# A change to a kernel

A Trainium2 kernel in raw Bass. Each change is traced through the code before it is run; then its result is given, and at the end why.

## The inputs

From the reference program:

~~~python
D_MODEL = 1024
BATCH = 1
SEQ = 256
DEPTH = 2
GRID_W = 64
N_MIXERS = 2
NA_HEADS = 16
NA_HEAD_DIM = D_MODEL // NA_HEADS
NA_KH = 8
NA_KW = 16
DA_HEADS = 8
DA_HEAD_DIM = D_MODEL // (2 * DA_HEADS)
Q_BLOCK = 128
T5_BUCKETS = 32
T5_MAX_DIST = 128
D_FF = 2816
CONV_WIDTH = 3
PLE_DIM = 256
N_NORMS = 5
N_A_LAYERS = (DEPTH + 1) // 2
N_B_LAYERS = DEPTH // 2
EPS = 1e-6
DEPTH_2 = 1
HG_HEADS = 4
HG_KDIM = 128
HG_VDIM = 128
HG_FDIM = HG_HEADS * HG_KDIM
HG_WIDTH = HG_HEADS * HG_VDIM
CHUNK = 64
MLA_HEADS = 4
Q_LORA = 256
KV_LORA = 128
NOPE_DIM = 128
ROPE_DIM = 64
V_DIM = 128
QK_DIM = NOPE_DIM + ROPE_DIM
MLA_WIDTH = MLA_HEADS * V_DIM
QBLOCK = 128
ROPE_THETA = 10000.0
MIX_WIDTH = HG_WIDTH + MLA_WIDTH
IN_SIZES = (HG_FDIM, HG_FDIM, HG_WIDTH, HG_WIDTH, Q_LORA, KV_LORA, ROPE_DIM)
IN_WIDTH = sum(IN_SIZES)
_drawn_inputs = setup_inputs
def setup_inputs(seed=0):
    out = dict(first_inputs(seed))
    for name, value in second_inputs(seed + 1).items():
        if name != "x":
            out[name + "_2"] = value
    return out
def setup_inputs(seed=0):
    import zlib
    import numpy as np
    out = dict(_drawn_inputs(seed))
    spreads = {}
    factors = {'ffn_conv_b': 3.507,
     'ln_ffn1_2': 8.0,
     'ln_mix_2': 6.291,
     'hg_out_norm_2': 26.36,
     'q_a_norm_2': 8.0,
     'kv_a_norm_2': 24.4,
     'ln_ffn2_2': 27.742,
     'ln_ple_2': 64.0,
     'ln_final_2': 8.238,
     'p_2': 3.441,
     'w_ple_gate_2': 5.162,
     'w_ple_proj_2': 3.444}
    for name, (base, spread) in spreads.items():
        noise = np.random.default_rng([zlib.crc32(name.encode()), seed]).standard_normal(out[name].shape)
        drawn = base * np.exp(spread * noise) if base else spread * noise
        out[name] = __import__('jax').numpy.asarray(drawn.astype(out[name].dtype))
    for name, factor in factors.items():
        out[name] = (out[name] * factor).astype(out[name].dtype)
    return out
~~~

## The kernel

This version passes the check below. Parts that the changes do not touch are left out, as marked.

~~~python
from contextlib import ExitStack
import math
import numpy as np
import concourse.bass as bass
from concourse import mybir
ALU = mybir.AluOpType
ACT = mybir.ActivationFunctionType
F32 = mybir.dt.float32
F32R = mybir.dt.float32r
I32 = mybir.dt.int32
AX = mybir.AxisListType
P = 128
S = 256
T = S // P
D = 1024
KT = D // P
BANK = 512
F = 2816
FT = F // P
FB = 256
STEPS = F // FB
EPS = 1e-6
# ... lines 23 to 26 left out
WORK = 4
NA_HEADS, NA_DIM = 16, 64
NA_ROWS, NA_W, RPB_H, RPB_W = 4, 64, 15, 31
# ... lines 30 to 56 left out
def plan(w):
    slabs = []
    G = {}
    H = {}
    B = {}
    count = {"g": 0, "h": 0, "used": 0, "down": 0, "acc": 0, "x": 0}
    ev = []
    E = {}
    cols = [0, 0]
    X = {}
    ACC = {}
    def stage(name, groups, parts=0):
        G[name] = count["g"]
        count["g"] += groups
        count["h"] += parts
        H[name] = count["h"]
    def add(src, k, n, key):
        if key == "used":
            count["used"] += 1
            key = ("used", count["used"])
        slabs.append((src, k, n, key))
    def t_slab(mat, c0, g):
        add(mat[:, c0:c0 + 256].rearrange("(k p) n -> p k n", p=P), KT, 256, ("bank", g))
    def n_slab(mat, kh, c0, n, key):
        add(mat[kh * 512:(kh + 1) * 512, c0:c0 + n].rearrange("(k p) n -> p k n", p=P), 4, n, key)
    def acc_slabs(mat, ph):
# ... lines 83 to 87 left out
        else:
            for i, key in enumerate(("used", ("acc", a + 3), "used", ("acc", a + 4))):
                n_slab(mat, i % 2, (i // 2) * 512, 512, key)
    def norm_stage(ph, t):
        if PHASES[ph] != "ple":
# ... lines 93 to 108 stand in the diff
            stage(f"pp{ph}", 4)
        norm_stage(ph, 0)
        if ph == 0:
            stage("vec", 1)
        B[ph] = len(slabs)
        if kind in ("na", "da"):
# ... lines 115 to 143 left out
            for n in range(HALVES):
                stage(f"c{ph}.{n}", 1)
                if n % 2:
                    i = n // 2
                    t_slab(mat, i % 2 * D + 256 * (i // 2), G[f"c{ph}.{n}"])
                attention_stages(gap(ph, n))
            attention_stages(tail(ph))
            B[f"wo{ph}"] = len(slabs)
# ... lines 152 to 161 stand in the diff
                a, a0, b, b0, c = w["w1_gate_2"][0], 0, w["w1_up_2"][0], 0, w["w1_down_2"][0]
# ... lines 163 to 172 stand in the diff
            pr = w["ple_w_proj"][layer] if ph < 6 else w["w_ple_proj_2"][0]
            ga = w["ple_w_gate"][layer] if ph < 6 else w["w_ple_gate_2"][0]
            norm_stage(ph, 1)
            add(pr.rearrange("(k p) n -> p k n", p=P), 2, D, ("bank", G[f"pp{ph}"] + 3))
            acc_slabs(ga, ph)
        else:
# ... lines 179 to 213 left out
            stage("omla", 2, 2)
            stage("ho", 2)
            stage("om", 2, 2)
            B["wo7"] = len(slabs)
# ... lines 218 to 224 stand in the diff
    n_slabs = len(slabs)
    ctx = ExitStack()
    with ctx:
        def sb(name, shape, dt=F32):
            return ctx.enter_context(nc.sbuf_tensor(name, shape, dt))
        def sem(name):
            return ctx.enter_context(nc.semaphore(name))
        acc = ctx.enter_context(nc.psum_tensor("acc", [P, 4, BANK], F32))
        work = ctx.enter_context(nc.psum_tensor("work", [P, WORK, BANK], F32))
        raw = sb("raw", [P, RAW, SLAB])
        w_hi = sb("w_hi", [P, RING, SLAB], F32R)
        w_lo = sb("w_lo", [P, RING, SLAB], F32R)
# ... lines 237 to 244 stand in the diff
        ident = sb("ident", [P, P])
        causal = sb("causal", [P, 384])
        vecT = sb("vecT", [P, N_VEC])
        convT = sb("convT", [P, 2, N_CONV])
        ssq = sb("ssq", [P, n_cols])
        ms = sb("ms", [P, n_cols])
        rstd = sb("rstd", [P, n_cols])
# ... lines 252 to 263 left out
        def z(a, b, shape=None, parts=P):
            v = Z[0:parts, a:b]
            if shape is None:
                return v
            names = "abcd"[:len(shape)]
            return v.rearrange(f"p ({' '.join(names)}) -> p {' '.join(names)}",
                               **{n: s for n, s in zip(names[1:], shape[1:])})
        qT, kT, vtok = z(0, 2048, (KT, S)), z(2048, 4096, (KT, S)), z(4096, 6144, (T, D))
        bias = z(6144, 9216, (8, 384))
# ... lines 273 to 278 stand in the diff
        qr, kr = z(4736, 5760, (4, S), ROPE), z(5760, 6016, None, ROPE)
        vm = z(6016, 7040, (T, 512))
# ... lines 281 to 287 left out
        U = sb("U", [P, P])
        vrow, crow = z(2048, 2176), z(2176, 2432, (2, P))
# ... lines 290 to 295 stand in the diff
        hi_done, lo_done = sem("hi_done"), sem("lo_done")
        used, down_done, acc_full = sem("slab_used"), sem("down_done"), sem("acc_full")
        gate_full, gate_ready = sem("gate_full"), sem("gate_ready")
        bank_full = [sem(f"bank_full{i}") for i in range(WORK)]
        bank_free = [sem(f"bank_free{i}") for i in range(WORK)]
        x_loaded = [sem(f"x_loaded{i}") for i in range(T)]
        taps_loaded = sem("taps_loaded")
        rows_loaded, late_rows_loaded, ident_ready, freq_ready = sem("rows_loaded"), sem("late_rows_loaded"), sem("ident_ready"), sem("freq_ready")
        lam_loaded, lam_sum, lam_exp = sem("lam_loaded"), sem("lam_sum"), sem("lam_exp")
        pos_loaded, rot_ready, trig_ready = sem("pos_loaded"), sem("rot_ready"), sem("trig_ready")
        t5_loaded, eb_stored = sem("t5_loaded"), sem("eb_stored")
        bias_dma, consts_ready = sem("bias_dma"), sem("consts_ready")
        rpb_loaded, wmask_ready, table_ready = sem("rpb_loaded"), sem("wmask_ready"), sem("table_ready")
        gb_loaded = sem("gb_loaded")
        prow_loaded = sem("prow_loaded")
        sq_done, rstd_done = sem("sq_done"), sem("rstd_done")
        xn_ready, x_ready = sem("xn_ready"), sem("x_ready")
        part_hi, part_ready = sem("part_hi"), sem("part_ready")
# ... lines 314 to 319 stand in the diff
        f_sig, f_ready, lg_ready, kin_ready = sem("f_sig"), sem("f_ready"), sem("lg_ready"), sem("kin_ready")
        dec_in, dec_done, qk_ready, mask_ready = sem("dec_in"), sem("dec_done"), sem("qk_ready"), sem("mask_ready")
        out_ready, stored = sem("out_ready"), sem("stored")
        dve_chain, pool_chain = sem("dve_chain"), sem("pool_chain")
        sems = {"used": used, "down": down_done, "acc": acc_full, "gate": gate_full}
        def full(eng, g):
            eng.wait_ge(bank_full[g % WORK], g // WORK + 1)
        def evacuated(eng, g):
            eng.wait_ge(bank_free[g % WORK], g // WORK + 1)
        def open_bank(pe, g):
            if g >= WORK:
                evacuated(pe, g - WORK)
            return work[:, g % WORK, :]
        def released(eng, n):
            key, value = slabs[n][3]
            if key == "bank":
                full(eng, value)
# ... lines 337 to 343 stand in the diff
            return {0: 0, 3: 2 * NA_HEADS, 7: 2 * NA_HEADS + 4 * DA_HEADS}[ph]
        def last(ph, what, u):
# ... lines 346 to 355 left out
        def bank(g, a=None):
            v = work[:, g % WORK, :]
            return v if a is None else v.rearrange("p (a b) -> p a b", a=a)
# ... lines 359 to 364 left out
        def early_rows(eng):
            for (src, n), at in zip(rows[:7], starts[:7]):
                eng.dma_start(vrow[at:at + n, :], src.rearrange("(r p) -> r p", p=P)).then_inc(rows_loaded, 16)
        def late_rows(eng):
            for (src, n), at in zip(rows[7:], starts[7:]):
                eng.dma_start(vrow[at:at + n, :], src.rearrange("(r p) -> r p", p=P)).then_inc(late_rows_loaded, 16)
# ... lines 371 to 378 left out
        def _(sp):
            for t in range(T):
                sp.dma_start(x[:, t, :], w["x"][0, t * P:(t + 1) * P, :]).then_inc(x_loaded[t], 16)
            for n, (src, k, c, _) in enumerate(slabs):
                if n == RAW:
                    tap_rows(sp)
                if n >= RAW:
                    sp.wait_ge(lo_done, n - RAW + 1)
# ... lines 387 to 395 stand in the diff
            def link(ins):
                links[0] += 1
                ins.then_inc(pool_chain, 1)
                pool.wait_ge(pool_chain, links[0])
            def select(view, fill, steps, last):
                for i, (base, pattern, mult, op) in enumerate(steps):
# ... lines 402 to 405 left out
                    else:
                        link(ins)
            names, raised = list(E), [0]
# ... lines 409 to 417 stand in the diff
            def load_rpb(h0):
                for half in range(2):
                    src = bass.AP(w["na_rpb"].tensor, h0 * RPB_H * RPB_W + (4 + half) * RPB_W + 15 - 63,
# ... lines 421 to 444 left out
                   consts_ready)
            pool.wait_ge(table_ready, 4)
# ... lines 447 to 453 stand in the diff
                ins = pool.tensor_copy(ebr[:, 255 - hi + 1:255 - lo + 1], tT[:, b:b + 1].to_broadcast([8, hi - lo]))
                if b:
# ... lines 456 to 462 left out
            for ph in range(1, 10):
                powers(f"pre{ph}.1")
                if ph in (1, 4, 8):
                    src = w["p"][ph // 3, 0] if ph < 8 else w["p_2"][0, 0]
                    pool.dma_start(prow, src.rearrange("(t p) n -> p t n", p=P)).then_inc(prow_loaded, 16)
# ... lines 468 to 507 left out
        def _(act):
# ... lines 509 to 518 left out
            def square_sum(junk, v, col):
                act.activation(junk, v, ACT.Square, accum_out=ssq[:, col:col + 1]).then_inc(sq_done, 1)
# ... lines 521 to 526 left out
            def hT_part(g, t, q):
                part_hi_of(g, hT_hi[:, 4 * q:4 * q + 4, t * P:(t + 1) * P])
            def tile_parts(ph, t):
                if ph < 10:
# ... lines 531 to 548 stand in the diff
                feed(b + 6)
                pre(ph + 1, 0)
                tile_parts(ph + 1, 0)
# ... lines 552 to 557 left out
            def evac(g, dst, src, func=ACT.Copy):
                full(act, g)
                act.activation(dst, src, func).then_inc(bank_free[g % WORK], 1)
# ... lines 561 to 568 left out
            def weights_turned(ph, u):
                if ph == 0:
                    if 0 < u < 7:
                        full(act, G[f"V0.{u - 1}"])
                    for j in range(2):
                        dst = pts[:, j, :] if u < 7 else sc[:, j, :]
# ... lines 575 to 580 left out
            def head_squares(ph, u):
                g, c = G[f"V{ph}.{u}"], E[f"o{ph}.{u // 4}"][1]
                full(act, g)
                for a in range(2):
                    col = c + 2 * (u % 4) + 1 - a
                    act.activation(bank(g)[:, S + a * P:S + (a + 1) * P], bank(g)[:, a * P:(a + 1) * P], ACT.Square,
                                   accum_out=ssq[:, col:col + 1]).then_inc(sq_done, 1)
                o = xn[:, 1, u * P:(u + 1) * P]
                act.activation(bass.AP(o.tensor, o.offset, [o.ap[0], [-D, 2], [1, P]]), bank(g)[:, 0:S]
                               .rearrange("p (a b) -> p a b", a=2), ACT.Copy).then_inc(bank_free[g % WORK], 1)
            def output_parts(ph, q):
                dst = aux_hi if q == 0 else hT_hi[:, 4:8, :]
# ... lines 593 to 641 left out
            def attention7(base):
                g0, n = G["attm"], MLA_HEADS
                exps(7, 0, n, 0, 1)
                for u in range(n):
                    if u + 1 < n:
                        exps(7, u + 1, n, u + 1, 1)
                    g = g0 + 2 * u
                    if u >= 2:
                        full(act, g - 3)
# ... lines 651 to 657 stand in the diff
                    if c == FT - 1 and ple_next(ph):
                        part_hi_of(G[f"pT{ph + 1}"], aux_hi[:, 2:4, :])
                    if c % 2 == 0:
                        feed(b + 3 * j + 3)
                    if kind == "ffn":
# ... lines 663 to 675 stand in the diff
                nb = b + 3 * STEPS
                if ple_next(ph):
# ... lines 678 to 696 left out
            def gains(src, n):
                act.dma_start(gb[:, 0:n], bass.AP(src.tensor, src.offset, [[0, P], [1, n]])).then_inc(gb_loaded, 16)
            def mixer(b):
# ... lines 700 to 746 left out
                for i, m in enumerate(LEVELS[:-1]):
# ... lines 748 to 750 left out
                    src = bT.rearrange("p a (b h r) -> p (a b) h r", h=2, r=m)[:, :, 1, :] if m == 64 else dv[:, :, 1, :]
# ... lines 752 to 813 left out
        def _(dve):
            links, fed, parts = [0], [0], [0]
            def link(ins):
                links[0] += 1
                ins.then_inc(dve_chain, 1)
                dve.wait_ge(dve_chain, links[0])
# ... lines 820 to 827 left out
            def turned(jobs, gain, flip=()):
# ... lines 829 to 835 left out
                for i, (g, hi, lo_) in enumerate(jobs):
# ... lines 837 to 842 left out
                    src, dst = bank(g)[:, 0:n], h32[:, slot, 0:n]
# ... lines 844 to 855 left out
                    ins.then_inc(bank_free[g % WORK], 1)
# ... lines 857 to 867 left out
            def normed(ph, t):
                if f"n{ph}.{t}" in X:
                    i, c = E[f"pre{ph}.{t}"]
                    dve.wait_ge(rstd_done, i + 1)
                    for q in range(2):
                        half = slice(q * 512, (q + 1) * 512)
                        dve.tensor_scalar(xn[:, t, half], x[:, t, half], rstd[:, c:c + 1], None, ALU.mult)\
                            .then_inc(xn_ready, 1)
# ... lines 876 to 890 stand in the diff
                feed(b + 6)
                normed(ph + 1, 0)
# ... lines 893 to 899 left out
            def expand(u):
# ... lines 901 to 903 left out
                src = rpb[:, 2 * (u % 4) * 219:]
                dst = bias[:, 2 * (u % 2):2 * (u % 2) + 2, :]
                dve.tensor_tensor(dst.rearrange("p h (s c) -> p h s c", s=6),
                                  bass.AP(src.tensor, src.offset, [src.ap[0], [219, 2], [RPB_W, 6], [1, 64]]),
                                  bass.AP(wmask[:, :].tensor, wmask[:, :].offset,
                                          [wmask[:, :].ap[0], [0, 2], [0, 6], [1, 64]]), ALU.add).then_inc(table_ready, 1)
            def scores(ph, u):
# ... lines 911 to 923 left out
                dve.tensor_reduce(stat[:, u % 4, 0:4], sc[:, slot:slot + 2, :].rearrange("p s (a b) -> p (s a) b", a=2),
                                  AX.X, ALU.max, negate=True).then_inc(max_done, 1)
# ... lines 926 to 1006 left out
            def attention7(base):
                g0, n, u0, e0 = G["attm"], MLA_HEADS, units_before[7], exps_before(7)
                def scores7(u):
                    dve.wait_ge(s_full, u0 + u + 1)
                    dve.scalar_tensor_tensor(out=sc[:, u, :].rearrange("p (a b) -> p a b", a=2),
                                             in0=acc[:, u, :].rearrange("p (a b) -> p a b", a=2), scalar=QK ** -0.5,
                                             in1=window2(causal[:, :]), op0=ALU.mult, op1=ALU.add).then_inc(s_free, 1)
                    dve.wait_ge(s_free, u0 + u + 1)
                    dve.tensor_reduce(stat[:, u % 4, 0:2], sc[:, u, :].rearrange("p (a b) -> p a b", a=2),
                                      AX.X, ALU.max, negate=True).then_inc(max_done, 1)
                def output7(u):
# ... lines 1018 to 1025 left out
                    ins.then_inc(bank_free[g % WORK], 1)
                scores7(0)
                scores7(1)
                for u in range(n):
                    if u + 2 < n:
                        scores7(u + 2)
# ... lines 1032 to 1038 stand in the diff
                    g, j = up_bank(ph, c), c // 2
# ... lines 1040 to 1058 stand in the diff
                    dve.tensor_tensor(aux_lo[:, c % 2, :], hid32[:, c % 2, :], aux_hi[:, c % 2, :].bitcast(F32),
                                      ALU.subtract).then_inc(hid_ready, 1)
                    if c % 2 == 0 and c < FT - 2:
                        feed(b + 3 * j + 5)
                nb = b + 3 * STEPS
                if ple_next(ph):
                    feed(nb + 2)
                for t in range(T):
# ... lines 1067 to 1076 stand in the diff
                feed(nb + 5 if ple_next(ph) else nb + 2)
                tile_parts(ph + 1, 1)
            def mixer(b):
                feed(b + 4)
                for t in range(T):
                    i, c = E[f"ckv{t}"]
                    dve.wait_ge(rstd_done, i + 1)
                    g, cq = G[f"c{t}"], E[f"cq{t}"][1]
                    dve.tensor_scalar(cn[:, t, 0:QLORA], bank(g)[:, 0:QLORA], rstd[:, cq:cq + 1], None, ALU.mult)
                    dve.tensor_scalar(cn[:, t, QLORA:384], bank(g)[:, QLORA:384], rstd[:, c:c + 1], None, ALU.mult)\
                        .then_inc(bank_free[g % WORK], 1)
# ... lines 1088 to 1102 left out
                dve.tensor_tensor(x2, tmp[2], tmp[3], ALU.add).then_inc(rope_done, 1)
# ... lines 1104 to 1135 left out
                for i, m in enumerate(LEVELS[:-1]):
                    halves = dict(h=2, r=m)
# ... lines 1138 to 1173 left out
            def lambdas():
                dve.wait_ge(lam_loaded, 16)
                link(dve.tensor_tensor(lamp, lamr[:, :, 0, :], lamr[:, :, 1, :], ALU.mult))
                dve.tensor_reduce(lamc[:, 0:2], lamp, AX.X, ALU.add).then_inc(lam_sum, 1)
            def rotary():
# ... lines 1179 to 1193 left out
                src = flat
                for c in (c1, c2, c3):
                    link(dve.scalar_tensor_tensor(out=rot, in0=turns, scalar=-c, in1=src, op0=ALU.mult, op1=ALU.add))
                    src = rot
# ... lines 1198 to 1211 left out
            dve.tensor_copy(convT[:, :, :], bank(g)[:, 0:2 * N_CONV].rearrange("p (l c) -> p l c", l=2))\
                .then_inc(bank_free[g % WORK], 1)
            for ph, kind in enumerate(PHASES):
                b = B[ph]
                if kind in ("na", "da"):
# ... lines 1217 to 1219 left out
                    end_of_acc(ph, B[f"wo{ph}"], lambda t: post(ph, t))
                elif kind in ("ffn", "glu"):
                    ffn(ph, kind)
# ... lines 1223 to 1231 stand in the diff
                        for half in range(2):
# ... lines 1233 to 1247 stand in the diff
                pe.matmul(dst, stationary[0], moving[0], start=first, stop=False)
                pe.matmul(dst, stationary[0], moving[1], start=False, stop=False)
                return pe.matmul(dst, stationary[1], moving[0], start=False, stop=last)
            def slab(n):
                pe.wait_ge(lo_done, n + 1)
                k, c = slabs[n][1:3]
                return [r[:, n % RING, 0:k * c].rearrange("p (k n) -> p k n", k=k) for r in (w_hi, w_lo)]
            def both(pair, *at):
                return [v[at] for v in pair]
            hT, aux = (hT_hi, hT_lo), (aux_hi, aux_lo)
            every = slice(None)
            def cols(i, n=P):
                return slice(i * n, (i + 1) * n)
            def turn(g, blocks):
# ... lines 1262 to 1265 left out
                ins.then_inc(bank_full[g % WORK], 1)
            def columns(g, n):
                v, b = slab(n), open_bank(pe, g)
                for c in range(2):
                    for k in range(KT):
                        ins = product3(b[:, cols(c, S)], both(v, every, k, cols(c)), both(hT, every, k, every),
                                       k == 0, k == KT - 1)
                ins.then_inc(bank_full[g % WORK], 1)
            def turn_x(ph, t):
# ... lines 1275 to 1281 stand in the diff
                        pe.wait_ge(xn_ready, X[f"n{ph}.{t}"] - 1 + q)
                    g = G[f"n{ph}.{t}"] + q
                    b = open_bank(pe, g)
                    for i in range(4):
                        ins = pe.transpose(b[:, cols(i)], v[:, t, cols(4 * q + i)], ident[:, :])
                    ins.then_inc(bank_full[g % WORK], 1)
            def row_tile(banks, n, width, t, last, turn_at, ph):
                for i, b in enumerate(banks):
                    for kh in range(2):
# ... lines 1291 to 1299 left out
                        if kh == 1:
                            ins.then_inc(bank_full[b % WORK], 1)
                        elif last:
                            ins.then_inc(used, 1)
# ... lines 1304 to 1306 left out
            def turn_taps():
# ... lines 1308 to 1313 left out
                ins.then_inc(bank_full[g % WORK], 1)
            def rows(g, n, width, ph=None):
                for kh in range(2):
                    v = slab(n + kh)
                    for t in range(T):
# ... lines 1319 to 1324 left out
                        if kh == 1:
                            ins.then_inc(bank_full[(g + t) % WORK], 1)
                        elif t == 1:
                            ins.then_inc(used, 1)
# ... lines 1329 to 1373 left out
            def unit_values(ph, u):
                g = G[f"V{ph}.{u}"]
                b = open_bank(pe, g)
                for j in range(2 if ph == 0 else 1):
                    evacuated(pe, G[f"T{ph}.{u}"] + j)
                    if ph == 0:
                        wt, n, c0 = (pts if u < 7 else sc)[:, j, :], NA_DIM, (2 * u + j) * NA_DIM
                    else:
                        wt, n, c0 = pts[:, u % 2, :], P, u * P
# ... lines 1383 to 1394 left out
            def output_piece(ph, kh, t, half):
# ... lines 1396 to 1400 left out
                src, k0 = (aux, 0) if kh == 0 else (hT, 4)
# ... lines 1402 to 1404 left out
                if kh == 1:
                    ins.then_inc(acc_full, 1)
                elif t == 1:
                    ins.then_inc(used, 1)
# ... lines 1409 to 1427 left out
            def attention7():
                g0, n = G["attm"], MLA_HEADS
                def scores(u):
                    for a in range(2):
                        dst = acc[:, u, cols(a, S)]
# ... lines 1433 to 1437 left out
                for u in range(n):
# ... lines 1439 to 1445 left out
                    for a in range(2):
                        for k in range(T):
                            ins = pe.matmul(b[:, cols(a)], pts7[:, u % 2, cols(2 * k + a)], vm[:, k, cols(u)],
# ... lines 1449 to 1468 stand in the diff
                    for t in range(T):
# ... lines 1470 to 1477 stand in the diff
                        pe.wait_ge(prow_loaded, 16 * (ph // 3 + 1))
                        turn(G[f"pT{ph + 1}"], [prow[:, t, cols(k)] for k in range(2) for t in range(T)])
                    up(c)
                    down(c - 1)
                down(FT - 1)
                if ple_next(ph):
                    pe.wait_ge(part_ready, H[f"pT{ph + 1}"])
                    v = slab(B[ph + 1])
                    for i in range(4):
# ... lines 1487 to 1491 left out
                        ins.then_inc(bank_full[g % WORK], 1)
# ... lines 1493 to 1496 left out
            def mixer(b):
# ... lines 1498 to 1503 left out
                for t in range(T):
                    for i, (c0, c1) in enumerate(((0, 512), (512, 768))):
# ... lines 1506 to 1510 left out
                        ins.then_inc(bank_full[g % WORK], 1)
                v = slab(b + 3)
                for i in range(2):
# ... lines 1514 to 1518 left out
                    ins.then_inc(bank_full[g % WORK], 1)
# ... lines 1520 to 1654 left out
~~~

## The check

Each version is built for the chip and then run in the instruction-level simulator with its race detector on. The run must end, and the outputs must be finite and agree with the reference within bounds. A version can fail by a data race, a semaphore race, a deadlock, NaN or inf, wrong values, a read of memory that it has not written, or a refusal by the build. The simulator fills memory that was never written with NaN and refuses most reads of bytes that still belong to an earlier tile.

## Change 1, to the kernel above

~~~diff
--- before.py
+++ after.py
@@ -93,16 +93,16 @@
             count["x"] += 2
             X[f"n{ph}.{t}"] = count["x"]
         stage(f"n{ph}.{t}", 2, 2)
-    def event(name, n, scale, squares):
+    def event(name, n, scale, squares, halves=False):
         E[name] = (len(ev), cols[0])
-        cols[0] += n
+        cols[0] += 2 * n if halves else n
         cols[1] += squares
-        ev.append((n, scale, cols[1]))
+        ev.append((n, scale, cols[1], halves))
     def normalized(name):
         count["x"] += 1
         X[name] = count["x"]
     for t in range(T):
-        event(f"pre0.{t}", 1, 1.0 / D, 1)
+        event(f"pre0.{t}", 1, 1.0 / D, 2, True)
     for ph, kind in enumerate(PHASES):
         layer = ph // 3 if ph < 6 else 0
         if kind == "ple":
@@ -152,10 +152,10 @@
             acc_slabs(wo, ph)
         elif kind in ("ffn", "glu"):
             norm_stage(ph, 1)
-            stage(f"up{ph}", FT - 1)
+            stage(f"up{ph}", 2 * (FT - 1))
             if PHASES[ph + 1] == "ple":
                 stage(f"pT{ph + 1}", 1, 1)
-            stage(f"last_up{ph}", 1)
+            stage(f"last_up{ph}", 2)
             if kind == "ffn":
                 a, a0, b, b0, c = w["ffn_w_in"][layer], 0, w["ffn_w_in"][layer], F, w["ffn_w_out"][layer]
             elif ph == 6:
@@ -163,10 +163,11 @@
             else:
                 a, a0, b, b0, c = w["w2_gate_2"][0], 0, w["w2_up_2"][0], 0, w["w2_down_2"][0]
             B[f"down{ph}"] = count["down"]
+            B[f"tiles{ph}"] = (0, FT, 2 * FT, 3 * FT)[(1, 4, 6, 8).index(ph)]
             for j in range(STEPS):
-                add(a[:, a0 + j * FB:a0 + (j + 1) * FB].rearrange("(k p) n -> p k n", p=P), KT, FB, "used")
-                t_slab(b, b0 + j * FB, G[f"up{ph}"] + 2 * j + 1 if j < STEPS - 1 else G[f"last_up{ph}"])
-                count["down"] += 2
+                t_slab(a, a0 + j * FB, G[f"up{ph}"] + 4 * j + 2 if j < STEPS - 1 else G[f"last_up{ph}"])
+                t_slab(b, b0 + j * FB, G[f"up{ph}"] + 4 * j + 3 if j < STEPS - 1 else G[f"last_up{ph}"] + 1)
+                count["down"] += 2 if j < STEPS - 1 else 4
                 add(c[j * FB:(j + 1) * FB, :].rearrange("(k p) n -> p k n", p=P), 2, D,
                     ("down", count["down"]))
         elif kind == "ple":
@@ -218,7 +219,7 @@
             acc_slabs(w["w_out_2"][0], ph)
         for name in {"na": ("post0", "pre0", "post1", "pre1"), "da": ("post0", "pre0", "post1", "pre1"),
                      "ffn": ("post0", "post1", "pre0", "pre1")}.get(kind, ("pre0", "pre1")):
-            event(f"{name[:-1]}{ph if name[:4] == 'post' else ph + 1}.{name[-1]}", 1, 1.0 / D, 1)
+            event(f"{name[:-1]}{ph if name[:4] == 'post' else ph + 1}.{name[-1]}", 1, 1.0 / D, 2, True)
     return slabs, G, H, B, ev, E, X, ACC, cols[0]
 def two_blocks(nc, w, out):
     slabs, G, H, B, EV, E, X, ACC, n_cols = plan(w)
@@ -237,8 +238,8 @@
         x = sb("x", [P, T, D])
         xn = sb("xn", [P, T, D])
         h32 = sb("h32", [P, 2, BANK])
-        hT_hi = sb("hT_hi", [P, KT, S], F32R)
-        hT_lo = sb("hT_lo", [P, KT, S], F32R)
+        hT_both = sb("hT_both", [P, KT, 2, S], F32R)
+        hT_hi, hT_lo = hT_both[:, :, 0, :], hT_both[:, :, 1, :]
         aux_hi = sb("aux_hi", [P, 4, S], F32R)
         aux_lo = sb("aux_lo", [P, 4, S], F32R)
         gb = sb("gb", [P, D])
@@ -273,6 +274,7 @@
         rpb, sc, pts = z(7680, 9432), z(9432, 11480, (4, BANK)), z(11480, 12504, (2, BANK))
         pts7 = h32
         cbuf, glu, hid32 = z(0, 512, (2, S)), z(512, 1024, (2, S)), z(1024, 1536, (2, S))
+        gsum = z(1536, 2048, (2, S))
         pp, prow = z(2048, 4096, (T, D)), z(4096, 4608, (T, 256))
         cn, qtok = z(0, 768, (T, 384)), z(768, 2688, (T, 5 * QK))
         qn, kn = z(2688, 3712, (4, S)), z(3712, 4736, (4, S))
@@ -290,6 +292,7 @@
         lamr, lamp = z(2432, 2688, (2, 2, 64)), z(2688, 2816, (2, 64))
         invf, ang, rot, turns = z(2816, 2848), z(2848, 2976, (2, T, 32)), z(2976, 3104), z(3104, 3232)
         ebr = z(9216, 9728, None, 8)
+        junk = z(10240, 12288, (4, BANK))
         tT = sb("tT", [8, 32])
         eb_dram = nc.dram_tensor("eb", (8, 512), F32, kind="Internal").ap()
         landed = [sem(f"landed{i}") for i in range(RAW)]
@@ -314,6 +317,7 @@
         s_full, s_free, max_done = sem("s_full"), sem("s_free"), sem("max_done")
         exp_done, w_ready = sem("exp_done"), sem("w_ready")
         conv_done, act_done = sem("conv_done"), sem("act_done")
+        hid_done = sem("hid_done")
         hid_hi_done, hid_ready, sig_done = sem("hid_hi_done"), sem("hid_ready"), sem("sig_done")
         rope_done = sem("rope_done")
         lb_loaded, lb_max, lb_exp = sem("lb_loaded"), sem("lb_max"), sem("lb_exp")
@@ -337,7 +341,7 @@
             else:
                 eng.wait_ge(sems[key], value)
         def up_bank(ph, c):
-            return G[f"up{ph}"] + c if c < FT - 1 else G[f"last_up{ph}"]
+            return G[f"up{ph}"] + 2 * c if c < FT - 1 else G[f"last_up{ph}"]
         def ple_next(ph):
             return PHASES[ph + 1] == "ple"
         def exps_before(ph):
@@ -387,9 +391,11 @@
                 sp.dma_start(raw[:, n % RAW, 0:k * c].rearrange("p (k n) -> p k n", k=k), src)\
                     .then_inc(landed[n % RAW], 16)
             for t in range(T):
-                sp.wait_ge(out_ready, t + 1)
-                sp.dma_start(out[0, t * P:(t + 1) * P, :], xn[:, t, :]).then_inc(stored, 16)
-            sp.wait_ge(stored, 16 * T)
+                for q in range(2):
+                    half = slice(q * 512, (q + 1) * 512)
+                    sp.wait_ge(out_ready, 2 * t + q + 1)
+                    sp.dma_start(out[0, t * P:(t + 1) * P, half], xn[:, t, half]).then_inc(stored, 16)
+            sp.wait_ge(stored, 16 * 2 * T)
         @block.gpsimd
         def _(pool):
             links = [0]
@@ -409,9 +415,16 @@
             def powers(name):
                 while raised[0] <= names.index(name):
                     i, c = E[names[raised[0]]]
-                    n, scale, squares = EV[i]
-                    pool.wait_ge(sq_done, squares)
-                    link(pool.tensor_scalar(ms[:, c:c + n], ssq[:, c:c + n], scale, EPS, ALU.mult, ALU.add))
+                    n, scale, squares, halves = EV[i]
+                    if halves:
+                        pool.wait_ge(sq_done, squares - 1)
+                        link(pool.tensor_scalar(ms[:, c + 1:c + 2], ssq[:, c:c + 1], scale, EPS, ALU.mult, ALU.add))
+                        pool.wait_ge(sq_done, squares)
+                        link(pool.tensor_scalar(ms[:, c:c + 1], ssq[:, c + 1:c + 2], scale, ms[:, c + 1:c + 2],
+                                                ALU.mult, ALU.add))
+                    else:
+                        pool.wait_ge(sq_done, squares)
+                        link(pool.tensor_scalar(ms[:, c:c + n], ssq[:, c:c + n], scale, EPS, ALU.mult, ALU.add))
                     pool.tensor_tensor(rstd[:, c:c + n], ms[:, c:c + n], mhalf[:, 0:n], ALU.pow)\
                         .then_inc(rstd_done, 1)
                     raised[0] += 1
@@ -447,7 +460,7 @@
             load_rpb(8)
             powers("pre1.1")
             pool.wait_ge(t5_loaded, 16)
-            pool.wait_ge(x_ready, 2)
+            pool.wait_ge(x_ready, 4)
             link(pool.memset(ebr, 0.0))
             for b in range(16):
                 lo, hi = BUCKET_LO[b], BUCKET_LO[b + 1]
@@ -531,18 +544,20 @@
                     for q in range(2):
                         hT_part(G[f"n{ph}.{t}"] + q, t, q)
             def pre(ph, t):
-                if ph == 0:
-                    act.wait_ge(x_loaded[t], 16)
-                else:
-                    act.wait_ge(x_ready, 2 * (ph - 1) + t + 1)
-                square_sum(xn[:, t, :], x[:, t, :], E[f"pre{ph}.{t}"][1])
+                for q in range(2):
+                    if ph:
+                        act.wait_ge(x_ready, 4 * (ph - 1) + 2 * t + q + 1)
+                    elif q == 0:
+                        act.wait_ge(x_loaded[t], 16)
+                    half = slice(q * 512, (q + 1) * 512)
+                    square_sum(xn[:, t, half], x[:, t, half], E[f"pre{ph}.{t}"][1] + q)
             def post(ph, t):
-                if ph in ACC:
-                    act.wait_ge(acc_full, ACC[ph] + 2 * t + 2)
-                else:
-                    act.wait_ge(down_done, B[f"down{ph}"] + FT - 1 + t)
-                square_sum(xn[:, t, :].rearrange("p (a b) -> p a b", a=2), acc[:, 2 * t:2 * t + 2, :],
-                           E[f"post{ph}.{t}"][1])
+                for q in range(2):
+                    if ph in ACC:
+                        act.wait_ge(acc_full, ACC[ph] + 2 * t + q + 1)
+                    else:
+                        act.wait_ge(down_done, B[f"down{ph}"] + FT - 1 + 2 * t + q)
+                    square_sum(junk[:, 2 * t + q, :], acc[:, 2 * t + q, :], E[f"post{ph}.{t}"][1] + q)
             def end_of_acc(ph, b, finish):
                 feed(b + 5)
                 finish(0)
@@ -651,7 +666,7 @@
                     evac(g, pts7[:, u % 2, :].rearrange("p (a b) -> p a b", a=4), bank(g, 4))
                     feed(base + min(u + 1, 3))
             def ffn(ph, kind):
-                b, c0 = B[ph], B[f"down{ph}"]
+                b, c0, d0 = B[ph], B[f"tiles{ph}"], B[f"down{ph}"]
                 feed(b + 3)
                 for c in range(FT):
                     j, g = c // 2, up_bank(ph, c)
@@ -663,13 +678,13 @@
                         act.wait_ge(conv_done, c0 + c + 1)
                         act.activation(glu[:, c % 2, :], cbuf[:, c % 2, :], ACT.Gelu_apprx_tanh).then_inc(act_done, 1)
                     else:
-                        full(act, g)
-                        act.activation(glu[:, c % 2, :], bank(g)[:, 0:S], ACT.Silu).then_inc(act_done, 1)
+                        evacuated(act, g)
+                        act.activation(glu[:, c % 2, :], gsum[:, c % 2, :], ACT.Silu).then_inc(act_done, 1)
                     if c % 2 == 0:
                         feed(b + 3 * j + 4)
                     if c >= 2:
-                        act.wait_ge(down_done, c0 + c - 1)
-                    evacuated(act, g)
+                        act.wait_ge(down_done, d0 + c - 1)
+                    act.wait_ge(hid_done, c0 + c + 1)
                     act.activation(aux_hi[:, c % 2, :], hid32[:, c % 2, :], ACT.Copy).then_inc(hid_hi_done, 1)
                     if c % 2 == 0 and c < FT - 2:
                         feed(b + 3 * j + 5)
@@ -876,15 +891,18 @@
             def post(ph, t):
                 i, c = E[f"post{ph}.{t}"]
                 i_gain = {0: 0, 1: 1, 3: 2, 4: 3}[ph]
-                dve.wait_ge(rstd_done, i + 1)
                 if t == 0:
                     dve.wait_ge(gb_loaded, 16 * (i_gain + 1))
-                halves = "p (a b) -> p a b"
-                link(dve.scalar_tensor_tensor(out=xn[:, t, :].rearrange(halves, a=2), in0=acc[:, 2 * t:2 * t + 2, :],
-                                              scalar=rstd[:, c:c + 1],
-                                              in1=gb[:, :].rearrange(halves, a=2),
-                                              op0=ALU.mult, op1=ALU.mult))
-                dve.tensor_tensor(x[:, t, :], x[:, t, :], xn[:, t, :], ALU.add).then_inc(x_ready, 1)
+                for q in range(2):
+                    dve.wait_ge(sq_done, EV[i][2] - 1 + q)
+                    half = slice(q * 512, (q + 1) * 512)
+                    ins = dve.tensor_tensor(xn[:, t, half], acc[:, 2 * t + q, :], gb[:, half], ALU.mult)
+                link(ins)
+                dve.wait_ge(rstd_done, i + 1)
+                for q in range(2):
+                    half = slice(q * 512, (q + 1) * 512)
+                    dve.scalar_tensor_tensor(out=x[:, t, half], in0=xn[:, t, half], scalar=rstd[:, c:c + 1],
+                                             in1=x[:, t, half], op0=ALU.mult, op1=ALU.add).then_inc(x_ready, 1)
             def end_of_acc(ph, b, finish):
                 feed(b + 5)
                 finish(0)
@@ -1032,7 +1050,7 @@
                     output7(u)
                     feed(base + min(u + 1, 3))
             def ffn(ph, kind):
-                b, c0 = B[ph], B[f"down{ph}"]
+                b, c0, d0 = B[ph], B[f"tiles{ph}"], B[f"down{ph}"]
                 layer = ph // 3
                 feed(b + 3)
                 for c in range(FT):
@@ -1040,19 +1058,28 @@
                     if c == FT - 1 and ple_next(ph):
                         turned([(G[f"pT{ph + 1}"], aux_hi[:, 2:4, :], aux_lo[:, 2:4, :])], None)
                     full(dve, g)
+                    src, hid = gsum[:, c % 2, :], hid32[:, c % 2, :]
+                    dve.tensor_reduce(src, bank(g).rearrange("p (e s) -> p s e", e=2), AX.X, ALU.add)\
+                        .then_inc(bank_free[g % WORK], 1)
                     if kind == "ffn":
-                        src, dst = bank(g), cbuf[:, c % 2, :]
+                        evacuated(dve, g)
+                        dst = cbuf[:, c % 2, :]
                         tap = [convT[:, layer, k * FT + c:k * FT + c + 1] for k in range(4)]
-                        link(dve.tensor_scalar(dst, src[:, 0:S], tap[1], tap[3], ALU.mult, ALU.add))
+                        link(dve.tensor_scalar(dst, src, tap[1], tap[3], ALU.mult, ALU.add))
                         link(dve.scalar_tensor_tensor(out=dst[:, 1:S], in0=src[:, 0:S - 1], scalar=tap[0],
                                                       in1=dst[:, 1:S], op0=ALU.mult, op1=ALU.add))
                         dve.scalar_tensor_tensor(out=dst[:, 0:S - 1], in0=src[:, 1:S], scalar=tap[2],
                                                  in1=dst[:, 0:S - 1], op0=ALU.mult, op1=ALU.add).then_inc(conv_done, 1)
+                    if c >= 2:
+                        dve.wait_ge(hid_hi_done, c0 + c - 1)
+                    full(dve, g + 1)
+                    dve.tensor_reduce(hid, bank(g + 1).rearrange("p (e s) -> p s e", e=2), AX.X, ALU.add)\
+                        .then_inc(bank_free[(g + 1) % WORK], 1)
                     if c % 2 == 0:
                         feed(b + 3 * j + 3)
+                    evacuated(dve, g + 1)
                     dve.wait_ge(act_done, c0 + c + 1)
-                    dve.tensor_tensor(hid32[:, c % 2, :], glu[:, c % 2, :], bank(g)[:, S:2 * S], ALU.mult)\
-                        .then_inc(bank_free[g % WORK], 1)
+                    dve.tensor_tensor(hid, glu[:, c % 2, :], hid, ALU.mult).then_inc(hid_done, 1)
                     if c % 2 == 0:
                         feed(b + 3 * j + 4)
                     dve.wait_ge(hid_hi_done, c0 + c + 1)
@@ -1067,10 +1094,11 @@
                     if kind == "ffn":
                         post(ph, t)
                     else:
-                        dve.wait_ge(down_done, c0 + FT - 1 + t)
-                        xv = x[:, t, :].rearrange("p (a b) -> p a b", a=2)
-                        dve.scalar_tensor_tensor(out=xv, in0=acc[:, 2 * t:2 * t + 2, :], scalar=0.5, in1=xv,
-                                                 op0=ALU.mult, op1=ALU.add).then_inc(x_ready, 1)
+                        for q in range(2):
+                            dve.wait_ge(down_done, d0 + FT - 1 + 2 * t + q)
+                            xv = x[:, t, q * 512:(q + 1) * 512]
+                            dve.scalar_tensor_tensor(out=xv, in0=acc[:, 2 * t + q, :], scalar=0.5, in1=xv,
+                                                     op0=ALU.mult, op1=ALU.add).then_inc(x_ready, 1)
                 for t in range(T):
                     normed(ph + 1, t)
                 tile_parts(ph + 1, 0)
@@ -1223,9 +1251,10 @@
                 elif kind == "mix":
                     mixer(b)
                     def add(t):
-                        dve.wait_ge(acc_full, ACC[7] + 2 * t + 2)
-                        xv = x[:, t, :].rearrange("p (a b) -> p a b", a=2)
-                        dve.tensor_tensor(xv, acc[:, 2 * t:2 * t + 2, :], xv, ALU.add).then_inc(x_ready, 1)
+                        for q in range(2):
+                            dve.wait_ge(acc_full, ACC[7] + 2 * t + q + 1)
+                            xv = x[:, t, q * 512:(q + 1) * 512]
+                            dve.tensor_tensor(xv, acc[:, 2 * t + q, :], xv, ALU.add).then_inc(x_ready, 1)
                     end_of_acc(ph, B["wo7"], add)
                 else:
                     def add_gated(t):
@@ -1233,15 +1262,16 @@
                             c = slice(half * 512, (half + 1) * 512)
                             dve.wait_ge(sig_done, 4 * (ph // 3 - (ph == 9)) + 2 * t + half + 1)
                             link(dve.tensor_tensor(xn[:, t, c], xn[:, t, c], pp[:, t, c], ALU.mult))
-                            ins = dve.tensor_tensor(x[:, t, c], x[:, t, c], xn[:, t, c], ALU.add)
-                        ins.then_inc(x_ready, 1)
+                            dve.tensor_tensor(x[:, t, c], x[:, t, c], xn[:, t, c], ALU.add).then_inc(x_ready, 1)
                     end_of_acc(ph, b + 1, add_gated)
             for t in range(T):
                 i, c = E[f"pre10.{t}"]
                 dve.wait_ge(rstd_done, i + 1)
                 dve.wait_ge(gb_loaded, 16 * 6)
-                dve.scalar_tensor_tensor(out=xn[:, t, :], in0=x[:, t, :], scalar=rstd[:, c:c + 1], in1=gb[:, :],
-                                         op0=ALU.mult, op1=ALU.mult).then_inc(out_ready, 1)
+                for q in range(2):
+                    half = slice(q * 512, (q + 1) * 512)
+                    dve.scalar_tensor_tensor(out=xn[:, t, half], in0=x[:, t, half], scalar=rstd[:, c:c + 1],
+                                             in1=gb[:, half], op0=ALU.mult, op1=ALU.mult).then_inc(out_ready, 1)
         @block.tensor
         def _(pe):
             def product3(dst, stationary, moving, first, last):
@@ -1275,7 +1305,7 @@
                 if ph == 10:
                     return
                 if PHASES[ph] == "ple":
-                    pe.wait_ge(x_ready, 2 * (ph - 1) + t + 1)
+                    pe.wait_ge(x_ready, 4 * (ph - 1) + 2 * t + 2)
                 v = x if PHASES[ph] == "ple" else xn
                 for q in range(2):
                     if v is xn:
@@ -1449,20 +1479,19 @@
                                             start=k == 0, stop=k == 1)
                     ins.then_inc(bank_full[(g + 1) % WORK], 1)
             def ffn(ph):
-                b0, c0 = B[ph], B[f"down{ph}"]
+                b0, c0 = B[ph], B[f"tiles{ph}"]
                 def up(c):
                     g, n = up_bank(ph, c), b0 + 3 * (c // 2)
-                    b = open_bank(pe, g)
                     for i in range(2):
-                        v = slab(n + i)
+                        v, b = slab(n + i), open_bank(pe, g + i)
                         for k in range(KT):
                             if c == 0 and i == 0 and k % 4 == 0:
                                 pe.wait_ge(part_ready, H[f"n{ph}.1"] - 1 + k // 4)
-                            ins = product3(b[:, cols(i, S)], both(v, every, k, cols(c % 2)), both(hT, every, k, every),
-                                           k == 0, k == KT - 1)
-                        if i == 0 and c % 2:
-                            ins.then_inc(used, 1)
-                    ins.then_inc(bank_full[g % WORK], 1)
+                            pe.matmul(b.rearrange("p (e s) -> p e s", e=2), v[0][:, k, cols(c % 2)], hT_both[:, k, :, :],
+                                      start=k == 0, stop=False)
+                            ins = pe.matmul(b[:, 0:S], v[1][:, k, cols(c % 2)], hT_hi[:, k, :],
+                                            start=False, stop=k == KT - 1)
+                        ins.then_inc(bank_full[(g + i) % WORK], 1)
                 def down(c):
                     v = slab(b0 + 3 * (c // 2) + 2)
                     pe.wait_ge(hid_ready, c0 + c + 1)
@@ -1470,8 +1499,8 @@
                         for half in range(2):
                             ins = product3(acc[:, 2 * t + half, :], both(aux, every, c % 2, cols(t)),
                                            both(v, every, c % 2, cols(half, 512)), c == 0, c == FT - 1)
-                        if c == FT - 1 or (c < FT - 2 and t == 1):
-                            ins.then_inc(down_done, 1)
+                            if c == FT - 1 or (c < FT - 2 and t == 1 and half == 1):
+                                ins.then_inc(down_done, 1)
                 up(0)
                 for c in range(1, FT):
                     if c == FT - 1 and ple_next(ph):
~~~

### Trace

1. Hunks in order.
- `event`: `halves` gives two columns; tuples of four; pre/post events count 2 squares.
- `up{ph}` 42 groups, `last_up` 2; `B["tiles"]`; gate slab now `("bank", ...)`; down count 2 or 4.
- `hT_both` [P, 8, 2, 256]; `gsum` at Z 1536..2048; `junk` at Z 10240..12288; semaphore `hid_done`.
- `up_bank`, SP output DMAs, Pool `powers`, Pool `x_ready` 4.
- ACT `pre`, `post`, `ffn`; DVE `post`, `ffn`, adders, output; PE `turn_x`, `up`, `down`.

2. Columns and squares. An event at c has squares in ssq c and c+1. Pool writes ms[c+1] = ssq[c]·scale+EPS after `squares - 1`, links, then ms[c] = ssq[c+1]·scale + ms[c+1], links, then rstd[c]. ACT alone raises `sq_done`, on a strict FIFO queue, in event order: na post0, pre0, post1, pre1; ffn post0, post1, pre0, pre1. The sum is the old mean plus EPS. Readers use column c. Closed by the two `link`s.

3. `x_ready`. Each phase now gives 4: `post` 2 per tile, glu 2 per tile, mix `add` 2, `add_gated` 2. ACT `pre` at ph=1, t=0 waits 1 and 2; t=1 waits 3 and 4; at ph=10, t=1, 39 and 40 of 40. `turn_x` waits 4(ph-1)+2t+2, both halves. Pool's 4 is the end of phase 0. Other waits on it, if any, are in omitted lines.

4. Does anything still own `xn` when DVE `post` writes it early, before rstd? Each tensor_tensor follows `sq_done` for its half. That square followed `acc_full` or the final `down_done`, after the PE reads of xn and after older ACT writes. The link on the second tensor_tensor covers the first, since VectorE is FIFO. Then x takes xn·rstd + x, and `x_ready` for half q follows the read of xn half q; ACT's next `pre` overwrites exactly that half. Ordered.

5. PSUM banks in `post`. ACT reads `acc[:, 2t+q]`; DVE reads that bank only after its square has finished, while ACT may be on bank 2t+q+1. The Trainium skill's PSUM page makes two engines in one bank and quadrant a collision, reads included; these are different banks. The tensor_tensor has one PSUM input and gb from SBUF, legal.

6. Is `acc_full` in tile-then-half order? The slab keys are a+3 for the half-0 kh-1 slab and a+4 for half 1. Half 0 is last used third, so the order is t0h0, t0h1, t1h0, t1h1. ACC+2t+q+1 names the right bank.

7. `junk` overlies the tail of sc and most of pts. In phases 0 and 3, PE reads of pts and sc precede the `acc_full` that ACT waits on; DVE score reads precede `max_done`, which ACT needed for its exponentials. In ffn the printed users of those bytes are gone. ebr ends at 9728. Some views of Z are omitted and cannot be checked.

8. Group numbers. Tile c uses G+2c and G+2c+1. The slabs of step j end with c=2j+1: G+4j+2 for gate, G+4j+3 for up, matching the keys; step 10 gives last_up and last_up+1. With pT: up 0..41, pT 42, last_up 43 and 44. PE opens 42 after 38 is freed, 43 after 39, 44 after 40; these belong to c=19 and c=20, which DVE releases before c=21. The middle trip c=10 opens 20 and 21 after 16 and 17 of c=8. Each group has one full increment in PE and one free increment in DVE. No cycle.

9. Removed `used` increments pair with the removed `"used"` keys, and feeding now waits for group 4j+2, the same matmul point. When DVE or ACT feeds during c=2j, up(2j+1) needs only the banks of c=2j-1 and down(2j-1), both already served. RING is not printed; the dependency is no later than before.

10. `down_done`. c=0..19 give 20, c=20 none, c=21 four: 24. The plan counts 10·2+4 = 24. Bases are 0, 24, 48, 72. ACT at c=2 waits d0+1, at c=21 d0+20, which is down(19). Final waits are d0+21+2t+q, up to d0+24. The tile counters start at 0, 22, 44, 66 for `act_done`, `hid_done`, `hid_hi_done`, `hid_ready`; `conv_done` runs only in phases 1 and 4, bases 0 and 22.

11. Arithmetic of `up`. The wide matmul writes 512 columns: w_hi·h_hi and w_hi·h_lo, with start at k=0 clearing and writing the whole bank. The next adds w_lo·h_hi in columns 0..255. The reduce over e sums both halves: the three products of product3. 512 fp32 is one bank. Is a missing stop on columns 256..511 harmful? The skill's PSUM page says last_mm behaves as flag 0; the bank is read after the final matmul's increment, and PE completes in order. A simulator check of this is not described.

12. ffn buffers. gsum: DVE reduce, then `evacuated` in DVE (conv) or ACT (Silu); rewritten at c+2 after `act_done` of c, which follows the conv reads through `conv_done`. hid32: rewritten at c≥2 after `hid_hi_done` c0+c-1, the copy of c-2. `evacuated(dve, g + 1)` guards the in-place multiply's read; `hid_done` guards ACT's copy; `hid_hi_done` then covers DVE's subtract. glu at c+2 follows ACT's `hid_done` wait at c. aux_hi waits for down(c-2), and aux_lo follows through `hid_hi_done`. Is gsum free on entry? It is the end of qT, or inside qtok before phase 8; those users end before `acc_full`.

13. `hT_both` views keep shape [P, 8, 256]; only the step between k changes to 512 elements. Printed uses slice k, tokens, or `4:8`, all expressible. hT_hi and hT_lo for every k are covered at c=0 by `part_ready` at k=0 and k=4, tile 1 being last. An omitted flattening of hT cannot be excluded.

14. gb is read earlier, after `gb_loaded` at t=0. Its reload lies in omitted lines; the last gb read still precedes the tile's `x_ready`. `add_gated` raises `x_ready` after xn half has been read, so ACT's junk write is safe. Output: `out_ready` counts 1..4 match 2t+q+1; `stored` reaches 64 = 16·2·T.

15. Space: n_cols grows by one column per pre/post event in three small tensors; hT is regrouped; gsum and junk sit inside Z, whose printed views reach 12504. The sum cannot be formed, but growth is small.

16. No fault was found in the printed lines. The riskiest new access is DVE's reduce into hid32, which has to follow ACT's copy of the older tile; `dve.wait_ge(hid_hi_done, c0 + c - 1)` names that copy, and DVE's `dve.wait_ge(hid_hi_done, c0 + c + 1)` in the older tile's own trip has already covered it. What stays open is the unstopped half bank and omitted uses of hT and Z. The forecast is a pass.

Verdict before the run: it passes the check (chance of passing: 80 in 100).

### Result

The version passed the check. It also gave the right result on a Trainium2 chip.

## Why change 1 passed

A near version deadlocked:

~~~text
DeadlockException: Deadlock detected!
simulate(): machine quiescent with 43 timeline(s) still parked — deadlock:
  core 0 I-1629: parked on SemWait { wait: SyncWait { sync_type: semaphore, id: 151, ant_name: Some("conv_done"), wait_mode: sem_ge_imm, wait_value: Some(25), wait_reg: None }, receive_overhead_ns: 8 }
  core 0 I-208: parked on SemWait { wait: SyncWait { sync_type: semaphore, id: 104, ant_name: Some("lo_done"), wait_mode: sem_ge_imm, wait_value: Some(74), wait_reg: None }, receive_overhead_ns: 0 }
[cut]
~~~

From that version to this one (the hunks that bear on the fault; 5 others are left out):

~~~diff
--- before.py
+++ after.py
@@ -164,7 +164,8 @@
                 a, a0, b, b0, c = w["w2_gate_2"][0], 0, w["w2_up_2"][0], 0, w["w2_down_2"][0]
             B[f"down{ph}"] = count["down"]
+            B[f"tiles{ph}"] = (0, FT, 2 * FT, 3 * FT)[(1, 4, 6, 8).index(ph)]
             for j in range(STEPS):
-                add(a[:, a0 + j * FB:a0 + (j + 1) * FB].rearrange("(k p) n -> p k n", p=P), KT, FB, "used")
-                t_slab(b, b0 + j * FB, G[f"up{ph}"] + 2 * j + 1 if j < STEPS - 1 else G[f"last_up{ph}"])
+                t_slab(a, a0 + j * FB, G[f"up{ph}"] + 4 * j + 2 if j < STEPS - 1 else G[f"last_up{ph}"])
+                t_slab(b, b0 + j * FB, G[f"up{ph}"] + 4 * j + 3 if j < STEPS - 1 else G[f"last_up{ph}"] + 1)
                 count["down"] += 2 if j < STEPS - 1 else 4
                 add(c[j * FB:(j + 1) * FB, :].rearrange("(k p) n -> p k n", p=P), 2, D,
@@ -664,5 +667,5 @@
                     feed(base + min(u + 1, 3))
             def ffn(ph, kind):
-                b, c0 = B[ph], B[f"down{ph}"]
+                b, c0, d0 = B[ph], B[f"tiles{ph}"], B[f"down{ph}"]
                 feed(b + 3)
                 for c in range(FT):
@@ -676,11 +679,11 @@
                         act.activation(glu[:, c % 2, :], cbuf[:, c % 2, :], ACT.Gelu_apprx_tanh).then_inc(act_done, 1)
                     else:
-                        full(act, g)
-                        act.activation(glu[:, c % 2, :], bank(g)[:, 0:S], ACT.Silu).then_inc(act_done, 1)
+                        evacuated(act, g)
+                        act.activation(glu[:, c % 2, :], gsum[:, c % 2, :], ACT.Silu).then_inc(act_done, 1)
                     if c % 2 == 0:
                         feed(b + 3 * j + 4)
                     if c >= 2:
-                        act.wait_ge(down_done, c0 + c - 1)
-                    evacuated(act, g)
+                        act.wait_ge(down_done, d0 + c - 1)
+                    act.wait_ge(hid_done, c0 + c + 1)
                     act.activation(aux_hi[:, c % 2, :], hid32[:, c % 2, :], ACT.Copy).then_inc(hid_hi_done, 1)
                     if c % 2 == 0 and c < FT - 2:
@@ -1048,5 +1051,5 @@
                     feed(base + min(u + 1, 3))
             def ffn(ph, kind):
-                b, c0 = B[ph], B[f"down{ph}"]
+                b, c0, d0 = B[ph], B[f"tiles{ph}"], B[f"down{ph}"]
                 layer = ph // 3
                 feed(b + 3)
@@ -1056,17 +1059,26 @@
                         turned([(G[f"pT{ph + 1}"], aux_hi[:, 2:4, :], aux_lo[:, 2:4, :])], None)
                     full(dve, g)
+                    src, hid = gsum[:, c % 2, :], hid32[:, c % 2, :]
+                    dve.tensor_reduce(src, bank(g).rearrange("p (e s) -> p s e", e=2), AX.X, ALU.add)\
+                        .then_inc(bank_free[g % WORK], 1)
                     if kind == "ffn":
-                        src, dst = bank(g), cbuf[:, c % 2, :]
+                        evacuated(dve, g)
+                        dst = cbuf[:, c % 2, :]
                         tap = [convT[:, layer, k * FT + c:k * FT + c + 1] for k in range(4)]
-                        link(dve.tensor_scalar(dst, src[:, 0:S], tap[1], tap[3], ALU.mult, ALU.add))
+                        link(dve.tensor_scalar(dst, src, tap[1], tap[3], ALU.mult, ALU.add))
                         link(dve.scalar_tensor_tensor(out=dst[:, 1:S], in0=src[:, 0:S - 1], scalar=tap[0],
                                                       in1=dst[:, 1:S], op0=ALU.mult, op1=ALU.add))
                         dve.scalar_tensor_tensor(out=dst[:, 0:S - 1], in0=src[:, 1:S], scalar=tap[2],
                                                  in1=dst[:, 0:S - 1], op0=ALU.mult, op1=ALU.add).then_inc(conv_done, 1)
+                    if c >= 2:
+                        dve.wait_ge(hid_hi_done, c0 + c - 1)
+                    full(dve, g + 1)
+                    dve.tensor_reduce(hid, bank(g + 1).rearrange("p (e s) -> p s e", e=2), AX.X, ALU.add)\
+                        .then_inc(bank_free[(g + 1) % WORK], 1)
                     if c % 2 == 0:
                         feed(b + 3 * j + 3)
+                    evacuated(dve, g + 1)
                     dve.wait_ge(act_done, c0 + c + 1)
-                    dve.tensor_tensor(hid32[:, c % 2, :], glu[:, c % 2, :], bank(g)[:, S:2 * S], ALU.mult)\
-                        .then_inc(bank_free[g % WORK], 1)
+                    dve.tensor_tensor(hid, glu[:, c % 2, :], hid, ALU.mult).then_inc(hid_done, 1)
                     if c % 2 == 0:
                         feed(b + 3 * j + 4)
@@ -1084,5 +1096,5 @@
                     else:
                         for q in range(2):
-                            dve.wait_ge(down_done, c0 + FT - 1 + 2 * t + q)
+                            dve.wait_ge(down_done, d0 + FT - 1 + 2 * t + q)
                             xv = x[:, t, q * 512:(q + 1) * 512]
                             dve.scalar_tensor_tensor(out=xv, in0=acc[:, 2 * t + q, :], scalar=0.5, in1=xv,
@@ -1468,18 +1480,17 @@
                     ins.then_inc(bank_full[(g + 1) % WORK], 1)
             def ffn(ph):
-                b0, c0 = B[ph], B[f"down{ph}"]
+                b0, c0 = B[ph], B[f"tiles{ph}"]
                 def up(c):
                     g, n = up_bank(ph, c), b0 + 3 * (c // 2)
-                    b = open_bank(pe, g)
                     for i in range(2):
-                        v = slab(n + i)
+                        v, b = slab(n + i), open_bank(pe, g + i)
                         for k in range(KT):
                             if c == 0 and i == 0 and k % 4 == 0:
                                 pe.wait_ge(part_ready, H[f"n{ph}.1"] - 1 + k // 4)
-                            ins = product3(b[:, cols(i, S)], both(v, every, k, cols(c % 2)), both(hT, every, k, every),
-                                           k == 0, k == KT - 1)
-                        if i == 0 and c % 2:
-                            ins.then_inc(used, 1)
-                    ins.then_inc(bank_full[g % WORK], 1)
+                            pe.matmul(b.rearrange("p (e s) -> p e s", e=2), v[0][:, k, cols(c % 2)], hT_both[:, k, :, :],
+                                      start=k == 0, stop=False)
+                            ins = pe.matmul(b[:, 0:S], v[1][:, k, cols(c % 2)], hT_hi[:, k, :],
+                                            start=False, stop=k == KT - 1)
+                        ins.then_inc(bank_full[(g + i) % WORK], 1)
                 def down(c):
                     v = slab(b0 + 3 * (c // 2) + 2)
~~~

The most fragile place is the counter base of the feed-forward phases. In the kernel before the change `down_done` rose 22 per feed-forward phase: 20 for c=0..19 and 2 for c=21. That equalled `FT`, so `B[f"down{ph}"]` could also serve as the base of `conv_done`, `act_done`, `hid_hi_done` and `hid_ready`, which rise once per tile. Per-half signals make c=21 give 4, hence 24 per phase; the plan follows with `count["down"] += 2 if j < STEPS - 1 else 4`.

This version splits the bases. `B[f"tiles{ph}"]` gives 0, 22, 44, 66 for the per-tile semaphores, and `d0 = B[f"down{ph}"]` gives 0, 24, 48, 72 for `down_done`.

The near version kept `c0 = B[f"down{ph}"]` for both. In phase 4, c=0, ACT waits `conv_done` at 24+0+1 = 25, exactly the message's value. After 22 tiles of phase 1, the first convolution of phase 4 raises it only to 23. DVE then waits `act_done` at 25, which ACT cannot raise, so neither moves. The `lo_done` wait at 74 is likely downstream of that stall. The deciding rule is in the code: a wait's base must equal the increments made by earlier phases.

The trace in hindsight. The forecast was right. Step 10 decided it: it counted 24 `down_done` increments per phase, kept the bases 0, 24, 48, 72 apart from the tile bases 0, 22, 44, 66, and gave `conv_done` bases 0 and 22. Step 16 named the `hid32` reuse as riskiest instead; that access is indeed guarded, already by DVE's `hid_hi_done` wait in the older tile's own trip. The pass settles for the checker, and the correct chip result supports, the bank half without a final stop and the regrouped `hT_both` views. Steps 3, 6, 7, 9 and 13 rest partly on left-out lines: other `x_ready` waits, the other slab branch, further views of Z, `RING` and unseen uses of hT.

To carry over. When a change makes one semaphore signal more often per phase, recount every other semaphore whose waits borrow its base, and check the first wait of the second phase, where the bases first differ.
